# A change to a kernel

A Trainium2 kernel in Tile. Each change is traced through the code before it is run; then its result is given, and at the end why.

## The inputs

From the reference program:

~~~python
D_MODEL = 1024
BATCH = 1
SEQ = 256
DEPTH = 2
N_HEADS_A = 8
HEAD_DIM_A = 64
KV_LATENT = 256
IDX_HEADS = 8
IDX_DIM = 64
TOPK_MAX = 256
Q_BLOCK = 128
SSM_D_INNER = 1024
SSM_HEADS = 16
SSM_HEAD_DIM = SSM_D_INNER // SSM_HEADS
SSM_GROUPS = 2
SSM_STATE = 128
SSM_CONV = 4
SSM_CHUNK = 128
SC_WIDTH = D_MODEL
SC_CONV = 3
D_FF = -(-8 * D_MODEL // (3 * 256)) * 256
EPS = 1e-6
A_SIZES = (N_HEADS_A * HEAD_DIM_A, KV_LATENT, IDX_HEADS * IDX_DIM, IDX_DIM, IDX_HEADS)
B_SIZES = (SSM_D_INNER, SSM_D_INNER + 2 * SSM_GROUPS * SSM_STATE, SSM_HEADS)
D_IN_EVEN = sum(A_SIZES) + sum(B_SIZES)
D_OUT_EVEN = N_HEADS_A * HEAD_DIM_A + SSM_D_INNER
DEPTH_2 = 1
HEAD_DIM = 64
FOX_HEADS = 8
SWA_HEADS = 8
SWA_KV_HEADS = 2
SWA_GROUP = SWA_HEADS // SWA_KV_HEADS
WINDOW = 128
ROPE_THETA = 10000.0
N_GROUPS = 8
EXPERTS_PER_GROUP = 8
N_EXPERTS = N_GROUPS * EXPERTS_PER_GROUP
TOP_K = 2
D_EXPERT = D_MODEL // 2
MOE_BLOCK = 128
FOX_W = FOX_HEADS * HEAD_DIM
N_IN = sum(IN_SPLITS)
def setup_inputs(seed=0):
    out = dict(first_inputs(seed))
    for name, value in second_inputs(seed + 1).items():
        if name != "x":
            out[name + "_2"] = value
    return out
def setup_inputs(seed=0):
    import zlib
    import numpy as np
    out = dict(_drawn_inputs(seed))
    spreads = {}
    factors = {'l0_kv_norm': 5.283,
     'l1_ffn_norm': 3.944,
     'b_gate_2': 8.0,
     'attn_sinks_2': 5.156,
     'b_group_2': 8.0,
     'b_expert_2': 7.894,
     'l0_conv_b': 2.671,
     'l0_ssm_norm': 3.369}
    for name, (base, spread) in spreads.items():
        noise = np.random.default_rng([zlib.crc32(name.encode()), seed]).standard_normal(out[name].shape)
        drawn = base * np.exp(spread * noise) if base else spread * noise
        out[name] = __import__('jax').numpy.asarray(drawn.astype(out[name].dtype))
    for name, factor in factors.items():
        out[name] = (out[name] * factor).astype(out[name].dtype)
    return out
~~~

## The kernel

This version passes the check below. Parts that the changes do not touch are left out, as marked.

~~~python
from contextlib import ExitStack
import itertools
import numpy as np
import concourse.bass as bass
import concourse.tile as tile
from concourse import mybir
F32 = mybir.dt.float32
F32R = mybir.dt.float32r
BF16 = mybir.dt.bfloat16
I32 = mybir.dt.int32
AF = mybir.ActivationFunctionType
ALU = mybir.AluOpType
AX = mybir.AxisListType
PSUM = bass.MemoryType.PSUM
P = 128
T = 256
D = 1024
KT = D // P
DFF = 2816
NSTEP = DFF // 256
EPS = 1e-6
# ... lines 22 to 25 left out
NE = 64
# ... lines 27 to 31 left out
NSLOT = 11
# ... lines 33 to 53 left out
    at, o = {}, 0
    for n, w in cols:
        at[n] = (o, w)
# ... lines 57 to 66 left out
class Turn:
    units = HALVES
    def __init__(self, net, gain, head=None):
# ... lines 70 to 73 left out
        self.ss = net.sm.tile([P, 2], F32, tag="ss", name="ss")
    def part(self, b, cols):
        net, nc = self.net, self.net.nc
        k0, k1 = (c // P for c in cols)
        ps = net.flip(b, range(k0, k1))
        ks, dst, n = slice(k0, k1), slice(b * P, b * P + P), k1 - k0
# ... lines 80 to 85 left out
    def done(self, b):
        self.net.square(self.ss, b)
    def rstd(self):
        return self.net.rstd_of(self.net.sm, self.ss, 2, D, "rstd")
class FinalTurn(Turn):
    def __init__(self, net):
        super().__init__(net, net.gain2)
        self.ss2 = net.sm.tile([P, 2], F32, tag="ss", name="ss2")
    def done(self, b):
        super().done(b)
        x = self.net.x[:, b]
        self.net.nc.vector.tensor_tensor(x, x, self.net.fn, op=ALU.mult)
        self.net.square(self.ss2, b)
class Routing:
# ... lines 100 to 102 left out
    def __init__(self, net):
        self.net, mp = net, net.moe
# ... lines 105 to 109 left out
        self.ss = mp.tile([P, 2], F32, name="ss3")
        self.lg = mp.tile([P, 2, 72], F32, name="lg")
        self.xT = [mp.tile([P, KT, P], F32, tag="xe", name="xT3", bufs=2) for _ in range(2)]
        self.ps, self.rest = {}, {}
    def part(self, b, cols):
        net, nc = self.net, self.net.nc
        k0, k1 = (c // P for c in cols)
        ps = net.flip(b, range(k0, k1))
# ... lines 118 to 131 left out
    def done(self, b):
        net, nc = self.net, self.net.nc
        net.square(self.ss, b)
        rstd = net.rstd_of(net.moe, self.ss[:, b:b + 1], 1, D, self.rstd[:, b:b + 1])
# ... lines 136 to 141 left out
    def rows(self, b, cols):
        net, nc = self.net, self.net.nc
        c0, c1 = cols
        x = net.x[:, b, c0:c1].rearrange("p (q j) -> p j q", j=8)
        if b:
            rest = self.xT[0][:, c0 // P:c1 // P].rearrange("p k t -> p (k t)")
# ... lines 148 to 150 left out
        g = net.xg[b][0][:, :, c0 // 8:c1 // 8]
# ... lines 152 to 158 left out
class Net:
# ... lines 160 to 166 left out
    def c(self, name, a=0, b=None):
        cst, (o, w) = next((t, at[name]) for t, at in ((self.kept, KO), (self.cst, DO), (self.cst0, LO)) if name in at)
        return cst[:, o + a:o + (w if b is None else b)]
    def c16(self, name, a=0, b=None):
        o, w = KO16[name]
        return self.kept16[:, o + a:o + (w if b is None else b)]
    def chunk(self, src, n=1024):
        nc = self.nc
        if self.ringslot is None:
# ... lines 176 to 187 left out
        mm(ps, sh, mh, start=start, stop=False, **kw)
        mm(ps, sh, ml, start=False, stop=False, **kw)
        mm(ps, sl, mh, start=False, stop=stop, **kw)
# ... lines 191 to 194 left out
    def btype(self, srcs, xh, xl, first=None, ps=None):
        ps = self.acc() if ps is None else ps
# ... lines 197 to 202 left out
    def rstd_of(self, pool, x, n, width, name):
        nc = self.nc
        r = pool.tile([P, n], F32, tag=name, name=name) if isinstance(name, str) else name
        nc.vector.tensor_scalar(r, x, 1.0 / width, EPS, op0=ALU.mult, op1=ALU.add)
        nc.gpsimd.tensor_tensor(r, r, self.mhalf[:, :n], op=ALU.pow)
        return r
    def row_of(self, cols, dst):
        n = len(cols)
        ps = self.wk()
# ... lines 212 to 215 left out
    def out_chunk(self, src, accs, yh, yl, kt, first):
        hi, lo = self.chunk(src)
        for b in range(2):
            for half in range(2):
                sl = slice(half * 512, half * 512 + 512)
                self.mm3(accs[b][half], yh[:, kt, b * P:b * P + P], yl[:, kt, b * P:b * P + P],
                         hi[:, sl], lo[:, sl], first, False)
    def residual(self, accs, b, cols, scale=None):
        nc, (c0, c1) = self.nc, cols
        xs, acc = self.x[:, b, c0:c1], accs[b][c0 // 512][:, c0 % 512:c0 % 512 + c1 - c0]
        if scale is None:
# ... lines 227 to 229 left out
    def out_last(self, srcs, ys, accs, first, turn, scale=None, loaded=None):
# ... lines 231 to 234 left out
        for b in range(2):
            for cols in units[b]:
                half, n, sl = cols[0] // 512, 0, slice(*cols)
                for (hi, lo), (yh, yl, kt) in zip(parts, ys):
                    self.mm3(accs[b][half][:, cols[0] - 512 * half:cols[1] - 512 * half],
                             yh[:, kt, b * P:b * P + P], yl[:, kt, b * P:b * P + P],
                             hi[:, sl], lo[:, sl], first and n == 0, n == len(ys) - 1,
                             skip_group_check=cols[0] % 512 > 0)
                    n += 1
                if not b:
                    self.residual(accs, b, cols, scale)
                    if turn:
                        turn.part(b, cols)
# ... lines 248 to 252 left out
        for cols in units[1]:
            with self.tc.high_priority(offset=HURRY):
                self.residual(accs, 1, cols, scale)
                if turn:
                    turn.part(1, cols)
# ... lines 258 to 261 left out
    def square(self, ss, b):
        junk = self.xt.tile([P, D], BF16, tag="xg", name="junk", bufs=2)
        self.nc.scalar.activation(junk, self.x[:, b], AF.Square, accum_out=ss[:, b:b + 1])
    def flip(self, b, ks):
        ps = self.wk()
# ... lines 267 to 275 left out
        nc.vector.tensor_tensor(rest, ps, b[0], op=ALU.subtract)
# ... lines 277 to 286 left out
    def attend(self, pool, b, qT, kT, v, vcol, mask, oh, ol, bias=None, sinks=None):
# ... lines 288 to 291 left out
        def scores(pr):
            par, q4 = pr % 2, pr // 2
            hs = [4 * q4 + par, 4 * q4 + 2 + par]
            rows = slice(par * 64, par * 64 + 64)
# ... lines 296 to 298 left out
            for j, h in enumerate(hs):
                if bias is not None:
# ... lines 301 to 304 left out
            nc.vector.tensor_reduce(mx[:, 0], ps[:, :, :ns], axis=AX.X, op=ALU.max)
            nc.vector.tensor_scalar(mx[:, 1], mx[:, 0], -0.125, None, op0=ALU.mult)
            if sinks is not None:
# ... lines 308 to 310 left out
            for j in range(2):
                nc.scalar.activation(pt[:, j, :ns], ps[:, j, :ns], AF.Exp, bias=mx[:, 1, j:j + 1], scale=0.125,
                                     accum_out=mx[:, 2, j:j + 1])
            if sinks is not None:
# ... lines 315 to 342 left out
        dst = slice(b * P, b * P + P)
        nc.scalar.activation(oh[:, :4, dst], o3, AF.Copy)
        nc.vector.tensor_tensor(ol[:, :4, dst], o3, oh[:, :4, dst].bitcast(F32), op=ALU.subtract)
    def begin(self, ctx, dense):
        tc = self.tc
        kp = ctx.enter_context(tc.tile_pool(name="kept", bufs=1))
# ... lines 349 to 351 left out
        self.mhalf = kp.tile([P, 4], F32, name="mhalf")
        cp = dense.enter_context(tc.tile_pool(name="const", bufs=1))
        self.cpool = cp
        self.sm = dense.enter_context(tc.tile_pool(name="small", bufs=2))
        self.x = cp.tile([P, 2, D], F32, name="x")
# ... lines 357 to 374 left out
    def layer0(self, turn):
        tc, nc, d = self.tc, self.nc, self.d
        with ExitStack() as ctx:
# ... lines 378 to 383 left out
            nc.vector.memset(self.mhalf, -0.5)
            warm = op.tile([P, 4], F32, name="warm")
            nc.scalar.activation(warm, self.mhalf, AF.Copy)
# ... lines 387 to 390 left out
            for q in range(4):
                if q % 2 == 0:
                    xr = self.ring.tile([P, 1024], F32, tag="raw", name="xr")
                sl = slice(q % 2 * 512, q % 2 * 512 + 512)
# ... lines 395 to 406 left out
            ss = self.sm.tile([P, 2], F32, tag="ss", name="ss")
            self.square(ss, 0)
            junk = self.xt.tile([P, D], BF16, tag="xg", name="junk", bufs=2)
            nc.vector.scalar_tensor_tensor(junk, self.x[:, 1], 1.0, self.x[:, 1], op0=ALU.mult, op1=ALU.mult,
                                           accum_out=ss[:, 1:2])
            rstd = self.rstd_of(self.sm, ss, 2, D, "rstd")
# ... lines 413 to 426 left out
            with tc.tile_pool(name="dsa", bufs=1) as dp:
# ... lines 428 to 443 left out
                for b in range(2):
# ... lines 445 to 450 left out
                    junk = self.xt.tile([P, D], BF16, tag="xg", name="junk", bufs=2)
                    nc.scalar.activation(junk[:, :256], ckv[:, b], AF.Square, accum_out=ssk[:, b:b + 1])
                nc.vector.tensor_tensor(ikT, accs[2][:, :T], rb, op=ALU.mult)
                rk = self.rstd_of(self.sm, ssk, 2, 256, "rk")
# ... lines 455 to 497 left out
                for b in range(2):
# ... lines 499 to 502 left out
                    for pr in range(4):
                        par, q4 = pr % 2, pr // 2
                        hs = [4 * q4 + par, 4 * q4 + 2 + par]
                        rows = slice(par * 64, par * 64 + 64)
# ... lines 507 to 546 left out
        ps = self.wk()
# ... lines 548 to 554 left out
        ps = self.wk()
# ... lines 556 to 606 left out
    def mamba(self, ctx, xs, zs, cb, dt, decays, yah, yal, turn):
        tc, nc, d, cv = self.tc, self.nc, self.d, self.cv
        mp = ctx.enter_context(tc.tile_pool(name="mam", bufs=1))
        ms = self.ms
        ms += [[mp.tile([P, 4, P], F32, name=f"m{q}{i}") for i in range(3)] for q in (2, 3)]
        xdt = mp.tile([P, 2, D], F32, name="xdt")
# ... lines 613 to 623 left out
        ss = mp.tile([P, 4], F32, name="ssg")
        def scan(q):
# ... lines 626 to 639 left out
            nc.scalar.activation(sq, y, AF.Square)
# ... lines 641 to 647 left out
        def group(g):
# ... lines 649 to 654 left out
            nc.scalar.copy(ss[:, 2 * g:2 * g + 2], ps[:, :2])
            return self.rstd_of(mp, ss[:, 2 * g:2 * g + 2], 2, 512, f"rg{g}")
        def project(c0, uh, ul, k0, scale, turn=None):
            accs = [[self.acc(), self.acc()] for _ in range(2)]
            turn = turn and turn()
            self.out_last([d["l0_out"][2 * c0 + c] for c in range(4)], [(uh, ul, k0 + c) for c in range(4)], accs,
# ... lines 661 to 683 left out
    def ffn_up(self, turn, ps, part, c, b):
        hi, lo = part
# ... lines 686 to 696 left out
    def ffn(self, turn, w, nxt):
        tc, nc, d = self.tc, self.nc, self.d
        with tc.tile_pool(name="ffn", bufs=2) as fp:
# ... lines 700 to 735 left out
            else:
                self.fn = fp.tile([P, D], F32, name="fn", bufs=1)
                nc.sync.dma_start(self.fn, d["final_norm"].partition_broadcast(P))
# ... lines 739 to 747 left out
            ys = [(hh, hl, 0), (hh, hl, 1), (*last, 0), (*last, 1)]
            turn = nxt()
            self.out_last([d[w + "_down"][2 * NSTEP - 4 + c] for c in range(4)], ys, accs, False, turn, rstd)
# ... lines 751 to 790 left out
    def angles(self, pool):
# ... lines 792 to 801 left out
        for unit in (4096.0, 1.0):
            nc.vector.tensor_scalar(n, ang, 1.0 / (2 * np.pi * unit), MAGIC, op0=ALU.mult, op1=ALU.add)
            nc.vector.tensor_scalar(n, n, MAGIC, None, op0=ALU.subtract)
            for part in TWO_PI:
                nc.vector.scalar_tensor_tensor(ang, n, -part * unit, ang, op0=ALU.mult, op1=ALU.add)
# ... lines 807 to 823 left out
    def mixer(self, turn):
        tc, nc, d = self.tc, self.nc, self.d
        gates_pool = tc.tile_pool(name="b2", bufs=1)
        with gates_pool as gp:
# ... lines 828 to 830 left out
            with tc.tile_pool(name="att2", bufs=1) as ap:
                xh, xl = turn.xh, turn.xl
                r1, ss = turn.rstd(), turn.ss2
                rr = self.sm.tile([P, 2], F32, tag="rr", name="rr")
                nc.vector.tensor_tensor(rr, r1, r1, op=ALU.mult)
                nc.vector.tensor_tensor(ss, ss, rr, op=ALU.mult)
                r2 = self.rstd_of(self.sm, ss, 2, D, "r2")
# ... lines 838 to 926 left out
            for i in range(2):
                for s in range(2):
                    if i == 0 and s == 1:
                        self.slot(NMID - 1, mid[NMID - 1])
                    for j in range(2):
# ... lines 932 to 934 left out
                        for m in range(2):
                            c0 = m * P
                            for k in range(4):
                                self.mm3(ps[:, m * T:m * T + T], h3[:, k, c0:c0 + P], l3[:, k, c0:c0 + P],
# ... lines 939 to 941 left out
                for j in range(2):
                    sl = slice(4 * i + 2 * j, 4 * i + 2 * j + 2)
# ... lines 944 to 957 left out
    def slot(self, i, t=None):
        s = i % NSLOT
        if t is None:
# ... lines 961 to 966 left out
        else:
            src = self.d["w2"][e].rearrange("(c p) n -> p c n", p=P)
            dst = t.rearrange("p (c n) -> p c n", c=4)
            if e < NE - 1:
# ... lines 971 to 991 left out
        tiles = {}
# ... lines 993 to 1003 left out
    def route(self, rp, lg):
# ... lines 1005 to 1007 left out
        nc.vector.tensor_reduce(gm[:, :, 0], lg[:, :, :8], axis=AX.X, op=ALU.max)
# ... lines 1009 to 1015 left out
        nc.vector.tensor_reduce(sel, t4.rearrange("p b g j -> p b j g"), axis=AX.X, op=ALU.add)
# ... lines 1017 to 1027 left out
        eb = rp.tile([P, 2, NE], BF16, name="eb")
# ... lines 1029 to 1032 left out
        rk = rp.tile([P, 2, NE], F32, name="rk")
        ps = self.wk()
        nc.tensor.matmul(ps[:, :NE], self.c16("stri"), eb[:, 0], start=True, stop=True)
        nc.tensor.matmul(ps[:, NE:2 * NE], self.c16("ones"), eb[:, 0], start=True, stop=False)
        self.ranked = nc.tensor.matmul(ps[:, NE:2 * NE], self.c16("stri"), eb[:, 1], start=False, stop=True)
        nc.vector.scalar_tensor_tensor(rk, ps[:, :2 * NE].rearrange("p (b e) -> p b e", b=2), 1.0, eb,
# ... lines 1039 to 1042 left out
    def gates(self, rp):
# ... lines 1044 to 1049 left out
        for b in range(2):
            nc.scalar.activation(eg[:, b], lg[:, b, :8], AF.Exp, bias=ng[:, b:b + 1], accum_out=sg[:, b:b + 1])
# ... lines 1052 to 1059 left out
        nc.vector.tensor_reduce(ix, o1, axis=AX.X, op=ALU.max)
# ... lines 1061 to 1072 left out
        es = [rp.tile([P, 2, NE], F32, name=f"e{i}") for i in range(2)]
# ... lines 1074 to 1076 left out
        gt = rp.tile([P, 2, NE], F32, name="gt")
# ... lines 1078 to 1083 left out
        ps = self.wk()
        for b in range(2):
            nc.tensor.matmul(ps[:NE, 0:1], eb[:, b], self.c16("ones", 0, 1), start=b == 0, stop=b == 1)
        thr = rp.tile([NE, 7], F32, name="thr")
        more = rp.tile([NE, 1], F32, name="more")
        more16 = rp.tile([NE, 1], BF16, name="more16")
        nc.vector.tensor_scalar(thr, self.c("iota4", 0, 7)[:NE], 32.0, None, op0=ALU.mult)
        nc.vector.tensor_scalar(thr, thr, ps[:NE, 0:1], 0.0, op0=ALU.is_lt, op1=ALU.add, accum_out=more)
        nc.vector.tensor_copy(more16, more)
        ps = self.wk()
        mb = more16.to_broadcast([NE, P])
        nc.tensor.matmul(ps[:, :NE], mb, self.c16("stri")[:NE, :NE], start=True, stop=True)
        nc.tensor.matmul(ps[:, NE:2 * NE], mb, self.c16("tri")[:NE, :NE], start=True, stop=True)
        self.ends = rp.tile([P, NE], F32, name="ends")
        nc.vector.tensor_copy(self.ends, ps[:, NE:2 * NE])
        key = rp.tile([P, 2, NE], F32, name="key")
        kv = rp.tile([P, 2, NE], F32, name="kv")
        nc.vector.scalar_tensor_tensor(key, ps[:, None, :NE].to_broadcast([P, 2, NE]), 32.0, self.rk,
# ... lines 1102 to 1104 left out
        for i in range(2):
            nc.vector.tensor_tensor(kv, key, es[i], op=ALU.mult)
            nc.vector.tensor_reduce(self.keys[:, i], kv, axis=AX.X, op=ALU.add)
        self.nmore = rp.tile([1, 1], I32, name="nmore")
        nc.vector.tensor_copy(self.nmore, self.ends[0:1, NE - 1:NE])
    def gather(self, dest, sel, n):
        nc = self.nc
        per = 512 // n
# ... lines 1113 to 1130 left out
    def factors(self, sel, n):
        nc = self.nc
        ps = self.wk()
        for e in range(n):
            for b in range(2):
                for c in range(4):
                    nc.tensor.matmul(ps[32 * c:32 * c + 32, 3 * e:3 * e + 3], sel[:, b, 32 * e:32 * e + 32],
                                     self.rs3[:, b], start=b == 0, stop=b == 1, tile_position=(0, 32 * c))
        rs = self.moe2.tile([P, 4], F32, tag="rs", name="rs", bufs=3)[:, :n]
        nc.vector.tensor_reduce(rs, ps[:, :3 * n].rearrange("p (e i) -> p e i", i=3), axis=AX.X, op=ALU.add)
# ... lines 1141 to 1151 left out
        h = pool.tile([P, 2, 64], F32, tag="h", name="h", bufs=2)
        nc.vector.tensor_tensor(h, p5[:, :, 1], sl, op=ALU.mult)
        return h
    def spread(self, pool, dg):
        nc = self.nc
        ps = self.wk()
        for b in range(2):
            nc.tensor.transpose(ps[:, b * P:b * P + P], dg[:, b], self.c("ident"))
        dT = pool.tile([P, T], F32, tag="dT", name="dT", bufs=2)
        nc.scalar.copy(dT, ps[:, :T])
        return dT
    def combine(self, y, dT, cs=range(4), last=False, busy=0):
        nc = self.nc
        for b in range(2):
            for c in cs:
                r = slice(32 * c, 32 * c + 32)
                nc.tensor.matmul(self.res[c][:, b * 256:b * 256 + 256], dT[r, b * P:b * P + P], y[r], start=False,
                                 stop=last and b == 1, tile_position=(32 * c, 0), skip_group_check=True)
                if busy and c % 2:
                    self.busy(y, busy)
    def sel(self, e, n):
        sel = self.moe2.tile([P, 2, P], BF16, tag="sel", name="sel", bufs=2)[:, :, :32 * n]
        i32 = self.c("iota4", 0, 32)
        for b in range(2):
            self.nc.vector.tensor_tensor(sel[:, b].rearrange("p (e s) -> p e s", e=n),
                                         i32[:, None, :].to_broadcast([P, n, 32]),
                                         self.rk[:, b, e:e + n, None].to_broadcast([P, n, 32]), op=ALU.is_equal)
        return sel
    def experts(self):
        tc, nc, d = self.tc, self.nc, self.d
        mp = self.moe2
        rs, h1 = {}, {}
        def gather(e, n, xe):
            sel = self.sel(e, n)
            self.gather(xe, sel, 32 * n)
            f = self.factors(sel, n)
            rs.update({e + i: f[:, i:i + 1] for i in range(n)})
        def up(e):
            h1[e] = ps = self.wk()
            w13 = [self.pieces.pop(3 * e + w) for w in range(2)]
            for j in range(8):
                for c in range(4):
                    o = (c // 2) * 2048 + (j % 4) * 512 + (c % 2) * 256
                    nc.tensor.matmul(ps[32 * c:32 * c + 32, :256], xe[:, j, e % 4 * 32:e % 4 * 32 + 32],
                                     w13[j // 4][:, o:o + 256], start=j == 0, stop=j == 7,
                                     tile_position=(0, 32 * c))
        for e in range(NE):
            last = e == NE - 1
            if e % 4 == 0:
                xe = self.moe.tile([P, 8, P], F32, tag="xe", name="xe", bufs=2)
                if e:
                    gather(e, 4, xe)
                else:
                    gather(0, 1, xe[:, :, :32])
            if e not in h1:
                up(e)
            if e == 0:
                gather(1, 3, xe[:, :, 32:])
                self.gates(self.rt)
            w2 = self.pieces.pop(3 * e + 2)
            dg = mp.tile([P, 2, P], F32, tag="dg", name="dg", bufs=2)
            for b in range(2):
                nc.vector.tensor_scalar(dg[:, b], self.c("iota4"), self.rk[:, b, e:e + 1], self.gt[:, b, e:e + 1],
                                        op0=ALU.is_equal, op1=ALU.mult)
            h = self.activate(mp, h1[e], rs[e])
            if e == 0:
                up(1)
            if e == NE - 2:
                self.busy(h.rearrange("p f n -> p (f n)"), 8)
            if last:
                self.finish(mp, h, w2, dg, fn)
                break
            ps = self.wk()
            for k in range(4):
                for c in range(4):
                    self.down(ps, h, w2, k, c)
            y = mp.tile([P, 256], F32, tag="y", name="y", bufs=2)
            nc.vector.tensor_copy(y, ps[:, :256])
            dT = self.spread(mp, dg)
            self.combine(y, dT, busy=e == NE - 2)
# ... lines 1232 to 1238 stand in the diff
                fn = self.slots[s].tile([P, 4096], F32, tag=f"w{s}", name="fn2")[:, :D]
                for half in range(2):
                    g = self.c("g_fin2", 4 * half, 4 * half + 4)
                    self.row_of([g[:, k:k + 1] for k in range(4)], fn[:, half * 512:half * 512 + 512])
    def busy(self, rhs, n, lhs=None):
        lhs = self.c("ident") if lhs is None else lhs
# ... lines 1245 to 1252 stand in the diff
        tc, nc, d = self.tc, self.nc, self.d
        ci = mp.tile([P, 1], F32, name="ci")
        nc.vector.memset(ci, 0.0)
        n = nc.values_load(self.nmore[0:1, 0:1], min_val=0, max_val=16,
                           skip_runtime_bounds_check_because="512 assignments hold at most 15 rounds past the first")
        with tc.If(n > 0), tc.For_i(0, n, 1):
            ne = mp.tile([1, NE], F32, name="ne")
            ef = mp.tile([1, 1], F32, name="ef")
            ei = mp.tile([1, 1], I32, name="ei")
            nc.vector.tensor_scalar(ne, self.ends[0:1], ci[0:1], 0.0, op0=ALU.is_le, op1=ALU.add, accum_out=ef)
            nc.vector.tensor_copy(ei, ef)
            r = nc.sync.value_load(ei[0:1, 0:1], min_val=0, max_val=NE - 1)
            io = mp.tile([P, P], F32, name="io")
            c32 = mp.tile([P, 1], F32, name="c32")
            nc.vector.tensor_scalar(c32, ci, 32.0, None, op0=ALU.mult)
            nc.vector.tensor_scalar(io, self.c("iota4"), c32, None, op0=ALU.add)
            nc.vector.tensor_scalar(ci, ci, 1.0, None, op0=ALU.add)
            sel = mp.tile([P, 2, 32], BF16, name="msel")
            dg = mp.tile([P, 2, P], F32, tag="dg", name="mdg", bufs=2)
            tt = mp.tile([P, P], F32, name="mtt")
            for b in range(2):
                k1, k2 = (self.keys[:, i, b:b + 1] for i in range(2))
                nc.vector.tensor_scalar(sel[:, b], io[:, :32], k1, None, op0=ALU.is_equal)
                nc.vector.scalar_tensor_tensor(sel[:, b], io[:, :32], k2, sel[:, b], op0=ALU.is_equal, op1=ALU.add)
                nc.vector.tensor_scalar(dg[:, b], io, k1, self.pr[:, 0, b:b + 1], op0=ALU.is_equal, op1=ALU.mult)
                nc.vector.tensor_scalar(tt, io, k2, self.pr[:, 1, b:b + 1], op0=ALU.is_equal, op1=ALU.mult)
                nc.vector.tensor_tensor(dg[:, b], dg[:, b], tt, op=ALU.add)
            xe = mp.tile([P, 8, 32], F32, name="mxe")
            self.gather(xe, sel, 32)
            rs = self.factors(sel, 1)
            ps = self.wk()
            for j in range(8):
                for i in range(2):
                    w = mp.tile([P, 512], F32, tag="mw", name="mw")
                    src = d[("w1", "w3")[i]][bass.ds(r, 1)].rearrange("e (p j) n -> p (e j n)", j=8)
                    nc.sync.dma_start(w, src[:, j * 512:j * 512 + 512])
                    for c in (2 * i, 2 * i + 1):
                        nc.tensor.matmul(ps[32 * c:32 * c + 32, :256], xe[:, j], w[:, c % 2 * 256:c % 2 * 256 + 256],
                                         start=j == 0, stop=j == 7, tile_position=(0, 32 * c))
            h = self.activate(mp, ps, rs)
            ps = self.wk()
            for k in range(4):
                src = d["w2"][bass.ds(r, 1)].rearrange("e (c p) n -> p (e c) n", p=P)
                for i in range(2):
                    w = mp.tile([P, 512], F32, tag="mw", name="mw")
                    nc.sync.dma_start(w, src[:, k, i * 512:i * 512 + 512])
                    for c in (2 * i, 2 * i + 1):
                        nc.tensor.matmul(ps[32 * c:32 * c + 32, :256],
                                         h[:, k % 2, (k // 2) * 32:(k // 2) * 32 + 32],
                                         w[:, c % 2 * 256:c % 2 * 256 + 256], start=k == 0, stop=k == 3,
                                         tile_position=(0, 32 * c))
            y = mp.tile([P, 256], F32, tag="y", name="y", bufs=2)
            nc.vector.tensor_copy(y, ps[:, :256])
            self.combine(y, self.spread(mp, dg))
    def finish(self, mp, h, w2, dg, fn):
# ... lines 1308 to 1339 stand in the diff
                nc.scalar.activation(o, o, AF.Copy, scale=r[:, 1:2])
            else:
                nc.vector.tensor_scalar(o, o, r[:, 0:1], None, op0=ALU.mult)
        for c0 in (0, 2):
            for b in range(2):
                if c0:
                    scale(b, 2, 3)
                    nc.vector.scalar_tensor_tensor(os[b][:, 3], res[3][b], r[:, b:b + 1], fn[:, 3],
                                                   op0=ALU.mult, op1=ALU.mult)
                else:
                    scale(b, 0, 2)
                nc.sync.dma_start(self.out[b * P:b * P + P, 256 * c0:256 * c0 + 512], os[b][:, c0:c0 + 2].rearrange("p c n -> p (c n)"))
def build(tc, d, out, dbg=None):
    net = Net(tc, d, out, dbg)
    with ExitStack() as ctx:
        net.outer = ctx
        with ExitStack() as dense:
            net.begin(ctx, dense)
            net.xt = dense.enter_context(tc.tile_pool(name="xt", bufs=1))
            with ExitStack() as bufs2:
                net.xt = bufs2.enter_context(tc.tile_pool(name="xt", bufs=1))
                with ExitStack() as accs:
                    net.psA = accs.enter_context(tc.tile_pool(name="psA", bufs=4, space=PSUM))
                    with ExitStack() as bufs:
                        net.ring = bufs.enter_context(tc.tile_pool(name="ring", bufs=6))
                        net.parts = bufs.enter_context(tc.tile_pool(name="parts", bufs=6))
                        turn = net.layer0(lambda: Turn(net, net.c("g_ffn0"), net.ffn_head("l0")))
                        net.dump("x1", net.x)
                        turn = net.ffn(turn, "l0", lambda: Turn(net, net.c("g_c1")))
                        net.dump("x1f", net.x)
                        turn = net.layer1(turn, lambda: Turn(net, net.c("g_ffn1"), net.ffn_head("l1")))
                        net.dump("x1c", net.x)
                        turn = net.ffn(turn, "l1", lambda: FinalTurn(net))
                    net.pieces, net.slots = {}, {}
                    net.parts = bufs2.enter_context(tc.tile_pool(name="parts2", bufs=3, reuse_waits="tile"))
                    net.open_slots("early", range(NEARLY))
                    net.ringslot = net.open_slots("ringslot", [NRING], False)[NRING]
                    net.turns = itertools.cycle(range(4))
                    rt = net.mixer(turn)
                psR = ctx.enter_context(tc.tile_pool(name="psR", bufs=1, space=PSUM))
                net.res = [psR.tile([P, 512], F32, name=f"res{c}") for c in range(4)]
            net.open_slots("late1", range(NMID2, NLATE1))
            net.rt = ctx.enter_context(tc.tile_pool(name="rt", bufs=1, side="right", reuse_waits="tile"))
            net.route(net.rt, rt.lg)
            net.row_tiles(net.rt, 1, range(1, 3))
            with tc.issue_after(net.routed.ins):
                for cols in rt.units[1]:
                    rt.rows2(1, cols)
                net.split_rstd(net.rt, rt.rstd)
            for c in range(4):
                with tc.issue_after(net.ranked.ins if c == 3 else rt.last.ins):
                    tc.nc.tensor.matmul(net.res[c].rearrange("p (b n) -> p b n", b=2), net.c("ident"),
                                        net.x[:, :, 256 * c:256 * c + 256], start=True, stop=False,
                                        skip_group_check=True)
        net.open_slots("late", range(NLATE1, NSLOT))
        net.moe2 = ctx.enter_context(tc.tile_pool(name="moe2", bufs=1, side="right", reuse_waits="tile"))
        net.experts()
def b_tiles(w):
    n = w.shape[1] // P
    return np.ascontiguousarray(w.reshape(KT, P, n, P).transpose(2, 1, 0, 3).reshape(n, P, 1024))
def a_tiles(w, m=512):
    n = w.shape[1] // m
    return np.ascontiguousarray(w.reshape(4, 2, P, n, m).transpose(3, 0, 2, 1, 4).reshape(4 * n, P, 2 * m))
def o_tiles(w):
    return np.ascontiguousarray(w.reshape(-1, P, 1024))
def kcols(g):
    return g.reshape(-1, P).T
def rep(v):
    return np.broadcast_to(v.reshape(1, -1), (P, v.size))
def layouts(i):
    f = np.float32
    d = {}
    d["x"] = np.ascontiguousarray(i["x"].reshape(2, P, D).transpose(1, 0, 2))
    d["xT"] = np.ascontiguousarray(i["x"].reshape(T, KT, P).transpose(2, 1, 0).reshape(P, KT * T))
    r = np.arange(P)
    k, l = r[:, None], r[None, :]
    half = np.arange(32, dtype=f)
    z = np.zeros((P, P), f)
    cst = {
        "ident": np.eye(P, dtype=f), "tri": (k <= l).astype(f), "stri": (k < l).astype(f),
# ... lines 1420 to 1452 left out
    for n in ("l0", "l1"):
        gu = np.concatenate([i[n + "_w_gate"].reshape(D, NSTEP, 256), i[n + "_w_up"].reshape(D, NSTEP, 256)], 2)
        d[n + "_gu"], d[n + "_gu_b"] = a_tiles(gu[:, 0]), b_tiles(gu[:, 1:].reshape(D, -1))
# ... lines 1456 to 1472 left out
    d["w1"], d["w3"], d["w2"] = i["w1_2"][0], i["w3_2"][0], i["w2_2"][0]
    return d
def kernel(**inputs):
# ... lines 1476 to 1481 left out
    out = nc.dram_tensor("out_y", (T, D), F32, kind="ExternalOutput").ap()
# ... lines 1483 to 1485 left out
    return r.results[0]["out_y"].reshape(1, T, D)
~~~

## The check

Each version is built for the chip and then run in the instruction-level simulator with its race detector on. The run must end, and the outputs must be finite and agree with the reference within bounds. A version can fail by a data race, a semaphore race, a deadlock, NaN or inf, wrong values, a read of memory that it has not written, or a refusal by the build. The simulator fills memory that was never written with NaN and refuses most reads of bytes that still belong to an earlier tile. Tile gives a tile its slot at its first write; tiles of one tag take their slots in the order in which the code first writes them, while other ready work may be reordered; a deadlock over slots is found when the kernel is built. The race detector takes semaphore waits and drains, with what follows from them, as order. Queue order serves between TensorE's matmuls and transposes, except in the row-tile case below; on another engine it does not order a compute instruction's write after an earlier compute instruction's read, whatever the distance. It also counts as data races, when nothing orders them, two engines on one PSUM bank and 32-partition quadrant, reads included; two matmuls from different row tiles of one tiling mode into one bank and quadrant; and two Pool instructions in which different Q7 cores both read or both write the same 16 partitions, the cores being counted from each operand's start partition. A wait on an engine's compute instruction covers its earlier compute instructions. Most reads of SBUF or PSUM bytes last written under another tensor's name are refused, padding included.

## Change 1, to the kernel above

~~~diff
--- before.py
+++ after.py
@@ -1232,7 +1232,7 @@
             for i2 in range(3 * e, 3 * e + 3):
                 if i2 + NSLOT < 3 * NE:
                     self.slot(i2 + NSLOT)
-            if e == NE // 2 - 1:
+            if e == (3 * NE - NSLOT) // 3:
                 self.further(mp)
             if e == NE - 3:
                 s = (3 * NE - NSLOT) % NSLOT
@@ -1245,8 +1245,8 @@
         ps = self.wk()[:lhs.shape[-1], :rhs.shape[-1]]
         for _ in range(n):
             self.nc.tensor.matmul(ps, lhs, rhs, start=True, stop=True)
-    def down(self, ps, h, w2, k, c, o=None):
-        o = k * 1024 + c * 256 if o is None else o
+    def down(self, ps, h, w2, k, c):
+        o = k * 1024 + c * 256
         self.nc.tensor.matmul(ps[32 * c:32 * c + 32, :256], h[:, k % 2, (k // 2) * 32:(k // 2) * 32 + 32],
                               w2[:, o:o + 256], start=k == 0, stop=k == 3, tile_position=(0, 32 * c))
     def further(self, mp):
@@ -1308,32 +1308,51 @@
         nc = self.nc
         fn = fn.rearrange("p (c n) -> p c n", c=4)
         os = [self.moe.tile([P, 4, 256], F32, tag="xe", name="o", bufs=2) for _ in range(2)]
-        ss = mp.tile([P, 2, 4], F32, name="ssf")
-        s2 = mp.tile([P, 2], F32, name="s2f")
-        y = mp.tile([P, 256], F32, tag="y", name="y", bufs=2)
+        ss = mp.tile([P, 4, 2], F32, name="ssf")
+        part = mp.tile([P, 2], F32, name="partf")
+        r = mp.tile([P, 2], F32, name="rf")
         dT = self.spread(mp, dg)
         res = [[self.res[c][:, b * 256:b * 256 + 256] for b in range(2)] for c in range(4)]
-        def down(c0, c1):
+        ys = {}
+        def down(c):
             ps = self.wk()
             for k in range(4):
-                for c in range(c0, c1):
-                    self.down(ps, h, w2, k, c, c * 1024 + k * 256)
-            nc.vector.tensor_copy(y[32 * c0:32 * c1], ps[32 * c0:32 * c1, :256])
-        def add(c0, c1):
-            self.combine(y, dT, range(c0, c1), True)
-            for c in range(c0, c1):
+                for g in range(4):
+                    o = c * 1024 + k * 256 + g * 64
+                    nc.tensor.matmul(ps[32 * g:32 * g + 32, :64], h[:, k % 2, (k // 2) * 32:(k // 2) * 32 + 32],
+                                     w2[:, o:o + 64], start=k == 0, stop=k == 3, tile_position=(0, 32 * g))
+            ys[c] = mp.tile([P, 64], F32, tag="y", name="yf", bufs=2)
+            nc.vector.tensor_copy(ys[c], ps[:, :64])
+        def add(c):
+            for b in range(2):
+                for g in range(4):
+                    q = slice(32 * g, 32 * g + 32)
+                    nc.tensor.matmul(res[c][b][:, g * 64:g * 64 + 64], dT[q, b * P:b * P + P], ys[c][q], start=False,
+                                     stop=b == 1, tile_position=(32 * g, 0), skip_group_check=True)
+        def squares(c):
+            junk = mp.tile([P, 256], BF16, tag="junkf", name="junkf", bufs=2)
+            nc.scalar.activation(junk, res[c][0], AF.Square, accum_out=ss[:, c, 0:1])
+            if c < 3:
+                junk = mp.tile([P, 256], BF16, tag="junkf", name="junkf", bufs=2)
+                nc.scalar.activation(junk, res[c][1], AF.Square, accum_out=ss[:, c, 1:2])
                 for b in range(2):
-                    junk = mp.tile([P, 256], BF16, tag="junkf", name="junkf", bufs=2)
-                    nc.scalar.activation(junk, res[c][b], AF.Square, accum_out=ss[:, b, c:c + 1])
-                if c < 3:
-                    for b in range(2):
-                        nc.vector.tensor_tensor(os[b][:, c], res[c][b], fn[:, c], op=ALU.mult)
-        down(0, 3)
-        down(3, 4)
-        add(0, 3)
-        add(3, 4)
-        nc.vector.tensor_reduce(s2, ss, axis=AX.X, op=ALU.add)
-        r = self.rstd_of(mp, s2, 2, D, "rf")
+                    nc.vector.tensor_tensor(os[b][:, c], res[c][b], fn[:, c], op=ALU.mult)
+            else:
+                junk = mp.tile([P, 256], F32, tag="a", name="junkv", bufs=2)
+                nc.vector.tensor_copy(junk, res[c][1])
+                nc.vector.scalar_tensor_tensor(junk, junk, 1.0, junk, op0=ALU.mult, op1=ALU.mult,
+                                               accum_out=ss[:, c, 1:2])
+        for c in range(5):
+            if c < 4:
+                down(c)
+            if c:
+                add(c - 1)
+                squares(c - 1)
+            if c == 3:
+                nc.vector.tensor_reduce(part, ss[:, :3].rearrange("p c b -> p b c"), axis=AX.X, op=ALU.add)
+                nc.vector.tensor_scalar(part, part, 1.0 / D, EPS, op0=ALU.mult, op1=ALU.add)
+        nc.vector.scalar_tensor_tensor(r, ss[:, 3], 1.0 / D, part, op0=ALU.mult, op1=ALU.add)
+        nc.gpsimd.tensor_tensor(r, r, self.mhalf[:, :2], op=ALU.pow)
         def scale(b, c0, c1):
             o = os[b][:, c0:c1]
             if b:
~~~

### Trace

1. The hunks, in order.
- Hunk 1 moves `self.further(mp)` from `e == NE // 2 - 1` (31) to `e == (3 * NE - NSLOT) // 3`. It touches `self.res[0..3]`, tags `dg`, `y`, `mw` and the `wk()` PSUM tiles.
- Hunk 2 drops the `o` argument of `Net.down`.
- Hunk 3a, in `finish`: `ss` becomes [P,4,2]; new `part` [P,2] and `r` [P,2] named `rf`; `s2` and the [P,256] `y` go.
- Hunk 3b: the local `down(c)` writes one `wk()` tile per c, `ps[32g:32g+32, :64]`, `tile_position=(0, 32 * g)`, copied to `ys[c]` [P,64], tag `y`, bufs 2.
- Hunk 3c: `add(c)` writes `res[c][b][:, g*64:g*64+64]`, `tile_position=(32 * g, 0)`.
- Hunk 3d: `squares(c)`; for c = 3, b = 1 a VectorE copy and square through a tile of tag `a`.
- Hunk 3e: a loop over c in 0..4, a partial reduce at c = 3, the final `r` by VectorE and GpSimd.

2. Hunk 1. (192 − 11) // 3 = 181 // 3 = 60. At e = 59, i2 = 177, 178, 179 issue `slot(188..190)`. At e = 60, i2 = 180 gives `slot(191)`; 181 + 11 = 192 fails `i2 + NSLOT < 3 * NE`. So `further` now follows the last weight load in program order. Does it still come before the group on `res` is closed and read? `stop` is only raised on `res` at e = 63, by `add` in `finish` (`stop=b == 1`), and `further` calls `self.combine(y, self.spread(mp, dg))` with `last=False`, at e = 60. Its inputs `self.nmore`, `self.ends`, `self.keys` are written in `gates`, called at e = 0; the write of `self.pr` is left out. Are `dg` or `y` of expert 60 still live? `dg` is consumed by `self.spread(mp, dg)` and `y` by `self.combine(y, dT, busy=...)`, both above the call. `fn` is made at e = 61, after it. The pending `h1` entries: `up(e)` runs at the head of each trip, so none is held across the `If`. Nothing printed fails here.

3. Hunk 2. The remaining caller is `self.down(ps, h, w2, k, c)` in `experts`, which passed no `o`. The caller with six arguments is deleted in hunk 3. Same offsets as before.

4. Local `down(c)`: values. The old last-expert offset was `c * 1024 + k * 256`, 256 wide; the layout for e = NE − 1 is set in `slot`, lines left out. The new offset is `c * 1024 + k * 256 + g * 64`, 64 wide. For c = 0, k = 0: o = 0, 64, 128, 192. For c = 1, k = 2, g = 1: 1600..1664. For c = 3, k = 3, g = 3: 4032..4096, the same upper end as the old 3840 + 256. So `ps[32g + s, n]` holds slot s, output column 256c + 64g + n.

5. Local `down(c)`: accumulation bits. Four groups share one bank, each with `start=k == 0`. Does one start clear another's bits? The Trainium skill, PSUM — Partial Sum Buffer, states that a first matmul clears the bank only over the 32-partition quadrants it writes, and that groups in different quadrants are independent. Group g writes quadrant g alone (M = 32). The row position is 0 for all four, so these are column tiles, which that page allows on one bank. `tensor_copy(ys[c], ps[:, :64])` reads 128 × 64, all written by g = 0..3.

6. Slots of tag `y`. Order: down(0); down(1), add(0); down(2), add(1); down(3), add(2); add(3). `ys[2]` needs the slot of `ys[0]`, whose last reader add(0) precedes the matmuls of down(2) on TensorE. `ys[3]` likewise follows add(1). Two slots suffice; no cycle. 256 bytes fit the 1024-byte slot.

7. `add(c)`: operands. `dT[q, b*P:b*P+P]` is [32,128] starting at partition 32g; `ys[c][q]` is [32,64] from the same partition; position (32g, 0) matches. `dg` is built from `iota4` and the old code used `dT[r]` for every row group c, so each 32-row group carries the same slot map. Output column b·256 + 64g + n of `res[c]` matches step 4. The values are right.

8. `add(c)`: banks. `net.res = [psR.tile([P, 512], F32, ...) for c in range(4)]`: 512 × 4 B = 2 KiB, one bank per c. In the old `combine`, row tile c wrote `self.res[c]`, so each row tile had its own bank. Does that hold now? For c = 0, b = 0:
- g = 0: row tile 0, `res0` columns 0..63, partitions 0..127.
- g = 1: row tile 32, `res0` columns 64..127, partitions 0..127.
- g = 2: row tile 64, columns 128..191; g = 3: row tile 96, columns 192..255.
- b = 1 repeats this on columns 256..511.
All eight matmuls have K = 32, M = 128, one tiling mode, and write one bank in all four quadrants from four row tiles.

9. What orders g = 0 and g = 1? They are adjacent on the TensorE queue. Their inputs, `dT` and `ys[0]`, are both complete before g = 0, so any wait on ScalarE or VectorE sits in front of g = 0 and separates nothing after it. Their output columns are disjoint. Tile gives two TensorE instructions on a bank queue order only, and the check says queue order does not serve across row tiles. The same PSUM page states that different row tiles cannot access one bank at the same time, that software must synchronise them, and that a different address in the same bank and quadrant still collides. `skip_group_check=True` concerns the accumulation group and adds no wait. No printed line puts a semaphore or drain between them. This is the check's listed race: two matmuls from different row tiles of one mode into one bank and quadrant, first at add(0), b = 0, g = 0 against g = 1.

10. `squares`. ScalarE and VectorE both read `res[c]`; Tile serialises two engines on one bank within a tensor. For c = 3 the copy takes one PSUM input, and the square reads SBUF only, in place on the full tile. Tag `a` is probably used in `activate`, whose lines are left out, so its `bufs` and size cannot be compared; growth is at most 2 KiB per partition.

11. Final statistics. At c = 3 the loop runs squares(2) before the reduce, so `ss[:, :3]` is fully written. `ss[:, 3]` is written in squares(3) at c = 4, both columns, before `scalar_tensor_tensor(r, ss[:, 3], 1.0 / D, part, ...)`. That gives ss3/D + (ss0 + ss1 + ss2)/D + EPS. The GpSimd `pow` has SBUF operands only, and `mhalf` was set by `memset(self.mhalf, -0.5)` in `layer0`.

12. Weighing. Steps 2 to 7, 10 and 11 show no fault in printed lines; the tag `a` declaration is the one unseen point at build time. The row-tile collision of steps 8 and 9 lies in unconditional code and arises on every schedule. The forecast is a data race on the bank of `res0` at the first `add`.

Verdict before the run: it fails with a data race (chance of passing: 6 in 100).

### Result

The version failed with a data race.

~~~text
PsumBankConflict: PSUM bank conflict (core 0): PE WRITE(res0_9039) and the earlier PE WRITE(res0_9039) both use PSUM bank 4, partitions 0-31, and nothing orders them: the earlier instruction is PE instruction #12354 and engine PE is only synchronized with PE instructions through #12337. PSUM collision: two Tensor Engine matmuls from different row tiles (stationary operands at SBUF partitions 0 and 32, tiling mode 32x128) write the same PSUM bank quadrant (partitions 0-127 and 0-127) without ordering. The PE array runs different row tiles of one tiling mode concurrently; on trn2 this is NRT error 1004 (PSUM_COLLISION) at 4 or more fp32 columns per matmul and silently wrong sums at 1-2 columns.
Prior Instruction I-16388 :  PE Matmult wait:S[Activation_49]>=807 out=[dt.float32@res0_9039_set:[[512, 128], [1, 64]]] in=[dt.float32@yf_16367_set:[[64, 32], [1, 64]], dt.float32@dT_16348_set:[[256, 32], [1, 128]]] start_tensor_calc=False stop_tensor_calc=False tile_size=(32, 128) tile_position=(0, 0) 
Current Instruction I-16389 :  PE Matmult out=[dt.float32@res0_9039_set+64:[[512, 128], [1, 64]]] in=[dt.float32@yf_16367_set+2048:[[64, 32], [1, 64]], dt.float32@dT_16348_set+8192:[[256, 32], [1, 128]]] start_tensor_calc=False stop_tensor_calc=False tile_size=(32, 128) tile_position=(32, 0) 
~~~

## Trying a fix

Step 9 found this: I-16388 is add(0), b = 0, g = 0 and I-16389 is g = 1, row tiles 0 and 32 writing res0 (bank 4) at columns 0 and 64. One K=128 matmul per half, over block-diagonal ys, removes the row tiles and keeps down(c) four wide.

~~~diff
--- before.py
+++ after.py
@@ -1315,4 +1315,8 @@
         res = [[self.res[c][:, b * 256:b * 256 + 256] for b in range(2)] for c in range(4)]
         ys = {}
+        mask = mp.tile([P, 4], F32, name="maskf")
+        nc.vector.memset(mask, 0.0)
+        for g in range(4):
+            nc.vector.memset(mask[32 * g:32 * g + 32, g:g + 1], 1.0)
         def down(c):
             ps = self.wk()
@@ -1322,12 +1326,12 @@
                     nc.tensor.matmul(ps[32 * g:32 * g + 32, :64], h[:, k % 2, (k // 2) * 32:(k // 2) * 32 + 32],
                                      w2[:, o:o + 64], start=k == 0, stop=k == 3, tile_position=(0, 32 * g))
-            ys[c] = mp.tile([P, 64], F32, tag="y", name="yf", bufs=2)
-            nc.vector.tensor_copy(ys[c], ps[:, :64])
+            ys[c] = mp.tile([P, 256], F32, tag="y", name="yf", bufs=2)
+            nc.vector.tensor_tensor(ys[c].rearrange("p (g n) -> p g n", g=4),
+                                    ps[:, None, :64].to_broadcast([P, 4, 64]),
+                                    mask[:, :, None].to_broadcast([P, 4, 64]), op=ALU.mult)
         def add(c):
             for b in range(2):
-                for g in range(4):
-                    q = slice(32 * g, 32 * g + 32)
-                    nc.tensor.matmul(res[c][b][:, g * 64:g * 64 + 64], dT[q, b * P:b * P + P], ys[c][q], start=False,
-                                     stop=b == 1, tile_position=(32 * g, 0), skip_group_check=True)
+                nc.tensor.matmul(res[c][b], dT[:, b * P:b * P + P], ys[c], start=False, stop=b == 1,
+                                 skip_group_check=True)
         def squares(c):
             junk = mp.tile([P, 256], BF16, tag="junkf", name="junkf", bufs=2)
~~~

Each res bank now receives two full-array matmuls in queue order, so no pair of row tiles remains in add. Row group g of ys[c] is nonzero only in columns 64g to 64g+63, so the K=128 sum gives the same values. The y slot already has 1024 bytes; the mask adds 16 bytes before padding. The remaining risks are tight space, the broadcast views and a later fault in squares or the statistics, which the first stop hid. They look small. Chance of passing: 87 in 100.

The patched version passed the check.

The patched version passed, so the simulator bears out the race's cure and the values; it was not run on a chip. The patch cures the fault: `add` no longer uses row tiles. It gives up the four 64-column row-tile products, for one K=128 product that also multiplies zeros, and the plain copy into `ys[c]`. It keeps the loop over `c`, the split in `down(c)` and the move of `further`.

## Why change 1 failed

The deciding rule stands in the Trainium skill, PSUM — Partial Sum Buffer: different row tiles must not use one bank at once, software must order them, and disjoint columns do not help. Before the change, `combine` let row tile `32 * c` write only `self.res[c]`, one bank for each row tile. On a chip the fault would also show: 64 fp32 columns per matmul is above that page's threshold of 4, so the collision raises error 1004 (not run on a chip).

The trace in hindsight. Steps 8 and 9 decided it, and the first run bore them out. One reason in step 2 is too broad: `up(e)` does not run at the head of every trip, since `up(1)` runs in trip 0. For e = 60 and 61 it does, so nothing is held across the `If` at e = 60.

Steps 2, 4, 7 and 10 rested on left-out lines: the write of `self.pr`, the last expert's `w2` layout, the contents of `iota4`, and tag `a`. The build accepted tag `a`. The first run stopped at the first `add`, so it did not test the values. The patched version passed with `further` at e = 60, the `w2` offsets of `down(c)`, the shared slot map of `dT` and the new statistics all in place, which supports steps 2, 4 and 11 and the slot map of step 7. The 256 bytes in step 6 are those of `ys[c]` in the failing version: the patched `ys[c]` fills all 1024 bytes.

To carry over. When a change re-tiles matmuls with `tile_position=(32 * g, 0)`, list the PSUM bank and partitions that each row tile writes. Two row tiles of one tiling mode on one bank and quadrant can collide even at disjoint columns, unless a semaphore wait or a drain orders them.
